# A change to a kernel

A Trainium2 kernel in raw Bass. Each change is traced through the code before it is run; then its result is given, and at the end why.

## The inputs

From the reference program:

~~~python
D_MODEL = 2048
BATCH = 1
SEQ = 256
DEPTH = 1
CHUNK = 64
Q_BLOCK = 128
MIX_WIDTH = D_MODEL
ATTN_WIDTH = MIX_WIDTH // 2
RET_WIDTH = MIX_WIDTH - ATTN_WIDTH
ATTN_HEADS = 8
HEAD_DIM = ATTN_WIDTH // ATTN_HEADS
KV_HEADS = 2
KV_WIDTH = KV_HEADS * HEAD_DIM
IDX_HEADS = 16
IDX_DIM = 64
TOPK_MAX = 256
RET_HEADS = 8
RET_DK = RET_WIDTH // RET_HEADS
RET_DV = RET_WIDTH // RET_HEADS
ROT_BASE = 10000.0
N_GROUPS = 4
EXPERTS_PER_GROUP = 8
N_EXPERTS = N_GROUPS * EXPERTS_PER_GROUP
TOP_EXPERTS = 2
EXPERT_FF = D_MODEL // 4
EPS = 1e-6
IN_SPLITS = (ATTN_WIDTH, KV_WIDTH, KV_WIDTH,
             IDX_HEADS * IDX_DIM, IDX_DIM, IDX_HEADS,
             RET_WIDTH, RET_WIDTH, RET_WIDTH, RET_WIDTH)
IN_WIDTH = sum(IN_SPLITS)
kernel_name = "hybrid_dsa_retention_hmoe"
_drawn_inputs = setup_inputs
def setup_inputs(seed: int = 0) -> dict:
    key = jax.random.key(seed)
    ks = jax.random.split(key, 16)
    f32 = jnp.float32
    def nrm(k, shape, fan_in):
        return jax.random.normal(k, shape, f32) * (fan_in ** -0.5)
    def gain(k, shape):
        return 1.0 + 0.01 * jax.random.normal(k, shape, f32)
    return {
        "x": jax.random.normal(ks[0], (BATCH, SEQ, D_MODEL), f32),
        "norm1_g": gain(ks[1], (DEPTH, D_MODEL)),
        "w_in": nrm(ks[2], (DEPTH, D_MODEL, IN_WIDTH), D_MODEL),
        "q_norm_g": gain(ks[3], (DEPTH, HEAD_DIM)),
        "k_norm_g": gain(ks[4], (DEPTH, HEAD_DIM)),
        "idx_k_ln_w": gain(ks[5], (DEPTH, IDX_DIM)),
        "idx_k_ln_b": 0.01 * jax.random.normal(ks[6], (DEPTH, IDX_DIM), f32),
        "ret_norm_g": gain(ks[7], (DEPTH, RET_WIDTH)),
        "w_out": nrm(ks[8], (DEPTH, MIX_WIDTH, D_MODEL), MIX_WIDTH),
        "norm2_g": gain(ks[9], (DEPTH, D_MODEL)),
        "w_group": nrm(ks[10], (DEPTH, D_MODEL, N_GROUPS), D_MODEL),
        "w_router": nrm(ks[11], (DEPTH, N_GROUPS, D_MODEL, EXPERTS_PER_GROUP), D_MODEL),
        "w1": nrm(ks[12], (DEPTH, N_EXPERTS, D_MODEL, EXPERT_FF), D_MODEL),
        "w3": nrm(ks[13], (DEPTH, N_EXPERTS, D_MODEL, EXPERT_FF), D_MODEL),
        "w2": nrm(ks[14], (DEPTH, N_EXPERTS, EXPERT_FF, D_MODEL), EXPERT_FF),
    }
def setup_inputs(seed=0):
    import zlib
    import numpy as np
    out = dict(_drawn_inputs(seed))
    spreads = {}
    factors = {'q_norm_g': 5.297,
     'k_norm_g': 6.074,
     'idx_k_ln_b': 4.309,
     'ret_norm_g': 4.447,
     'norm2_g': 3.047}
    for name, (base, spread) in spreads.items():
        noise = np.random.default_rng([zlib.crc32(name.encode()), seed]).standard_normal(out[name].shape)
        drawn = base * np.exp(spread * noise) if base else spread * noise
        out[name] = __import__('jax').numpy.asarray(drawn.astype(out[name].dtype))
    for name, factor in factors.items():
        out[name] = (out[name] * factor).astype(out[name].dtype)
    return out
~~~

## The kernel

This version passes the check below. Parts that the changes do not touch are left out, as marked.

~~~python
import math
from contextlib import ExitStack
import numpy as np
import concourse.bass as bass
from concourse import mybir
F32 = mybir.dt.float32
F32R = mybir.dt.float32r
I32 = mybir.dt.int32
U32 = mybir.dt.uint32
ALU = mybir.AluOpType
ACT = mybir.ActivationFunctionType
AX = mybir.AxisListType.X
P = 128
SEQ, D = 256, 2048
TH = SEQ // P
C = D // P
CHUNK = 64
HEADS, HD, KV = 8, 128, 2
# ... lines 19 to 21 left out
EXPERTS, FF = 32, 512
J = FF // P
EPS = 1e-6
IN_WIDTH = 1024 + 256 + 256 + 1024 + 64 + 16 + 4 * 1024
AQ, AK, AV, IQ, IK, IW, RQ, RK, RV, RG = 0, 1024, 1280, 1536, 2560, 2624, 2640, 3664, 4688, 5712
NB = 512
IN_BLOCKS = ([(IQ, NB), (IQ + NB, 304), (IQ + NB + 304, 288)] + [(AQ, NB), (AQ + NB, NB), (AK, NB)]
             + [(RQ + i * NB, NB) for i in range(8)])
BLOCKS = len(IN_BLOCKS)
SLOTS = 32
TEAM = P // SLOTS
TEAMS = EXPERTS // TEAM
PASSES = SEQ // SLOTS
# ... lines 35 to 37 left out
OUT_BLOCKS = D // NB
OUT_ORDER = ([(nb, e) for half in range(2) for nb in range(2) for e in range(4 * half, 4 * half + 4)]
             + [(nb, e) for nb in range(2, OUT_BLOCKS) for e in range(BLOCK_UNITS)])
UNITS = UNITS_IN + len(OUT_ORDER)
OUT_DONE = [UNITS_IN + OUT_ORDER.index((nb, BLOCK_UNITS - 1)) + 1 for nb in range(OUT_BLOCKS)]
RAW = 4
SPLIT = 4
X_PARTS = 4
X_COLS = D // X_PARTS
# ... lines 47 to 52 stand in the diff
    0, 2, 4, 24, 44, 48, 52, 68, 84, 100, 116, 132, 148, 150, 158)
LOG_GAMMA = [math.log1p(-2.0 ** (-5 - h)) for h in range(HEADS)]
def chunk_slot(k):
    return (k + 8) % RING
def chunk_landed(k):
    return 16 * (k // RING + 1)
def build(nc, x, norm1_g, w_in, q_norm_g, k_norm_g, idx_k_ln_w, idx_k_ln_b, ret_norm_g, w_out,
          norm2_g, w_group, w_router, w1, w3, w2, consts, out):
    ctx = ExitStack()
    with ctx:
        def sb(name, shape, dt=F32):
            return ctx.enter_context(nc.sbuf_tensor(name, shape, dt))
        def sem(name):
            return ctx.enter_context(nc.semaphore(name))
        base = (nc.sbuf_base + 31) // 32 * 32
        ring = sb("ring", [P, RING, 2048])
        zT_hi, zT_lo, w_hi, w_lo = (
            nc.alloc_sbuf_tensor_at(name, [P, 4096], F32R, offset=base + i * 4 * 4096)
            for i, name in enumerate(("zT_hi", "zT_lo", "w_hi", "w_lo")))
        xs = sb("xs", [P, TH, D])
# ... lines 73 to 84 left out
        ps = ctx.enter_context(nc.psum_tensor("ps", [P, 8, 512], F32))
        proj = flat[:, :].rearrange("p (t n) -> p t n", t=TH)
        ident = const[:, IDENT:IDENT + P]
        before = const[:, BEFORE:BEFORE + P]
# ... lines 89 to 92 left out
        g2_row = flat[:, RV:RV + D]
# ... lines 94 to 113 left out
        def mixedT(c, n=1):
            base = (IN_WIDTH if c >= 4 else 0) + (c % 4) * SEQ
            return flat[:, base:base + n * SEQ]
# ... lines 117 to 131 left out
        sel = flat[:, rb + 1552:rb + 1616].rearrange("p (t e) -> p t e", t=TH)
        posm = flat[:, rb + 1616:rb + 1680].rearrange("p (t e) -> p t e", t=TH)
        h_e = flat[:, 0:2048].rearrange("p (c s) -> p c s", c=C)
        y_sb = flat[:, 2048:4096]
        pick_p = flat[:, 6800:7056].rearrange("p (t e s) -> p t e s", t=TH, e=TEAM)
        gate_p = flat[:, 7056:7312].rearrange("p (t e s) -> p t e s", t=TH, e=TEAM)
        gate_T = flat[:, 7312:7568]
# ... lines 139 to 145 stand in the diff
        w1_v = w1.rearrange("l e (q p c) f -> (l e) q p (c f)", q=4, c=4)
        w3_v = w3.rearrange("l e (q p c) f -> (l e) q p (c f)", q=4, c=4)
        w2_v = w2.rearrange("l e (p j) n -> (l e) p (j n)", j=J)
        landed = [sem(f"landed{i}") for i in range(RING)]
        x_in = [sem(f"x_in{i}") for i in range(X_PARTS)]
        ident_in, const_in, g1_in, gains_in = sem("ident_in"), sem("const_in"), sem("g1_in"), sem("gains_in")
        g_turned, g_ready = sem("g_turned"), sem("g_ready")
        ret_gain_in, g2_in, router_in = sem("ret_gain_in"), sem("g2_in"), sem("router_in")
        stored = sem("stored")
        ring_used = sem("ring_used")
        raw_landed = [sem(f"raw_landed{i}") for i in range(RAW)]
        hi_done, lo_done = sem("hi_done"), sem("lo_done")
        unit_used = sem("unit_used")
        z_done, z_turned = sem("z_done"), sem("z_turned")
        zT_hi_done, zT_lo_done = sem("zT_hi_done"), sem("zT_lo_done")
        zT_by_act, zT_by_dve = sem("zT_by_act"), sem("zT_by_dve")
        warmed, ssq_done, root_done, rstd_ready = sem("warmed"), sem("ssq_done"), sem("root_done"), sem("rstd_ready")
        evacuated = sem("evacuated")
        qk_ssq, qk_root, qk_done = sem("qk_ssq"), sem("qk_root"), sem("qk_done")
        qk_squared, qk_scaled = sem("qk_squared"), sem("qk_scaled")
        ik_var, ik_root = sem("ik_var"), sem("ik_root")
        eps_set = sem("eps_set")
        index_ready, rotated = sem("index_ready"), sem("rotated")
        bank_full, act_freed, dve_freed = sem("bank_full"), sem("act_freed"), sem("dve_freed")
        relu_read = sem("relu_read")
        scored, exp_done, prob_ready = sem("scored"), sem("exp_done"), sem("prob_ready")
        decay_ready, inner_ready = sem("decay_ready"), sem("inner_ready")
        ret_ssq, ret_root, ret_ready = sem("ret_ssq"), sem("ret_root"), sem("ret_ready")
        x2_done = sem("x2_done")
        ret_read, mix_hi, mix_lo, rt_hi = sem("ret_read"), sem("mix_hi"), sem("mix_lo"), sem("rt_hi")
        zT_copied, router_laid = sem("zT_copied"), sem("router_laid")
        logits_done, logits_read = sem("logits_done"), sem("logits_read")
        g_max, g_expd, e_max, e_expd = sem("g_max"), sem("g_expd"), sem("e_max"), sem("e_expd")
        sel_ready, ranks_done, flag_ready = sem("sel_ready"), sem("ranks_done"), sem("flag_ready")
        pick_ready, gather_done, h_e_ready = sem("pick_ready"), sem("gather_done"), sem("h_e_ready")
        gate_ready, gate_turned, gate_T_ready = sem("gate_ready"), sem("gate_turned"), sem("gate_T_ready")
# ... lines 182 to 187 stand in the diff
        def s(*us):
            return [("s", u, "dve") for u in us]
        def a(kind, *what):
            return [(kind, w, "act") for w in what]
        uses = a("gr", 0) + a("ik", 0) + a("iq", 0, 1, 2, 3)
        uses += a("dots", *[(0, jj, par) for jj in range(2) for par in range(2)])
        uses += a("dots", *[(1, jj, par) for jj in range(4) for par in range(2)])
# ... lines 195 to 200 left out
        number = {(kind, what): n for n, (kind, what, _) in enumerate(uses)}
# ... lines 202 to 205 left out
        def bank(kind, what):
            return ps[:, 4 + number[(kind, what)] % 4, :]
# ... lines 208 to 211 left out
        def unit(u):
            if u >= UNITS_IN:
                nb, e = OUT_ORDER[u - UNITS_IN]
                return BLOCKS + nb, (2 * e, 2 * e + 1), NB
# ... lines 216 to 219 left out
        def raw(u):
            n = 2 * unit(u)[2]
            return ring[:, 8 + u // 2 % RAW, (u % 2) * n:(u % 2 + 1) * n]
# ... lines 223 to 226 left out
        def _(sp):
            def load_x(i):
                cols = slice(i * X_COLS, (i + 1) * X_COLS)
                sp.dma_start(xs[:, :, cols], x_t[:, :, cols]).then_inc(x_in[i], 16)
            load_x(0)
            sp.dma_start(ident, consts[:, IDENT:IDENT + P]).then_inc(ident_in, 16)
            sp.dma_start(g_rows[:, :], norm1_g.rearrange("l (c p) -> (l c) p", p=P)).then_inc(g1_in, 16)
            for q in range(UNITS // 2):
# ... lines 235 to 237 left out
                if q >= RAW:
                    sp.wait_ge(lo_done, 2 * (q - RAW) + 2)
                at = ring[:, 8 + q % RAW, :]
                if 2 * q >= UNITS_IN:
                    nb, e = OUT_ORDER[2 * q - UNITS_IN]
                    src, c, col, n = w_out_v, 2 * e, nb * NB, NB
                else:
                    col, n = block_cols(q // 4)
                    src, c = w_in_v, q % 4 * 4
                sp.dma_start(at[:, 0:4 * n].rearrange("p (c n) -> p c n", c=4),
                             src[:, c:c + 4, col:col + n]).then_inc(raw_landed[q % RAW], 16)
            def load(k, src):
                sp.dma_start(ring[:, chunk_slot(k), :], src.rearrange("o p n -> (o p) n")).then_inc(landed[chunk_slot(k)], 16)
            def chunk(k, number):
                m = k % TEAM
                if k < UP_CHUNKS:
                    q, up = k // (2 * TEAM), k // TEAM % 2
                    return (w3_v if up else w1_v)[bass.ds(number * TEAM + m, 1), q]
                q = (k - UP_CHUNKS) // TEAM
                return w2_v[bass.ds(number * TEAM + m, 1), :, q * 2048:(q + 1) * 2048]
            def team(it, number):
# ... lines 259 to 269 stand in the diff
                elif k == RAW:
                    sp.wait_ge(unit_used, UNITS)
                load(k, chunk(k, 0))
# ... lines 273 to 290 stand in the diff
            for dst, src in ((gain_q, q_norm_g), (gain_k, k_norm_g), (ln_w, idx_k_ln_w), (ln_b, idx_k_ln_b)):
                pool.dma_start(dst, src.partition_broadcast(P).rearrange("p l n -> p (l n)")).then_inc(gains_in, 16)
            pool.dma_start(gr_rows[:, :], ret_norm_g.rearrange("l (h d) -> (l h) d", d=HD)).then_inc(ret_gain_in, 16)
            pool.dma_start(const[:, P:CONSTS], consts[:, P:CONSTS]).then_inc(const_in, 16)
            pool.wait_ge(gains_in, 64)
            for th in range(TH):
                pool.wait_ge(qk_scaled, th + 1)
# ... lines 298 to 303 left out
            for part, blocks in ((RQ, 8), (RK, 10)):
                pool.wait_ge(evacuated, 2 * blocks)
                for th in range(TH):
                    v = proj[:, th, part:part + 1024].rearrange("p (h a d) -> p h a d", h=HEADS, a=2)
# ... lines 308 to 316 left out
                    pool.tensor_tensor(v[:, :, 1, :], rot[:, 2], rot[:, 3], ALU.add).then_inc(rotated, 1)
# ... lines 318 to 325 left out
            pool.memset(y_sb, 0.0).then_inc(y_ready, 4)
            pool.memset(gate_T, 0.0).then_inc(gate_T_ready, 1)
        @block.scalar
        def _(act):
            def norm_root(dst, src, n, signal):
                nc.scalar.activation(dst, src, ACT.Sqrt, bias=st[:, EPS_AT:EPS_AT + 1], scale=1.0 / n).then_inc(signal, 1)
# ... lines 332 to 334 left out
            nc.scalar.copy(g_col[:, :], ps[:, 7, 0:C]).then_inc(g_ready, 1)
            act.wait_ge(g_ready, 1)
            def round_z(k):
                act.wait_ge(z_turned, k + 1)
                for c in (2 * k, 2 * k + 1):
                    nc.scalar.activation(zT_hi[:, c * 256:(c + 1) * 256], ps[:, k, c % 2 * 256:(c % 2 + 1) * 256],
                                         ACT.Copy, scale=g_col[:, c:c + 1]).then_inc(zT_hi_done, 1)
            def square_x(th):
                nc.scalar.activation(buf_b[:, th * D:(th + 1) * D], xs[:, th, :], ACT.Square,
                                     accum_out=st[:, SSQ + th:SSQ + th + 1]).then_inc(ssq_done, 1)
            def round_unit(u):
# ... lines 346 to 348 left out
                nc.scalar.copy(split(w_hi, u), raw(u)).then_inc(hi_done, 1)
            def evacuate(pos):
                col, n = block_cols(pos)
                act.wait_ge(unit_used, BLOCK_UNITS * (pos + 1))
                for th in range(TH):
                    nc.scalar.activation(proj[:, th, col:col + n], ps[:, 2 * (pos % 2) + th, 0:n],
                                         ACT.Silu if col >= RG else ACT.Copy,
                                         scale=st[:, RSTD + th:RSTD + th + 1]).then_inc(evacuated, 1)
            def take(kind, what, dst, extra=None, func=None):
                act.wait_ge(bank_full, number[(kind, what)] + 1)
                if extra is not None:
                    act.wait_ge(*extra)
                src = bank(kind, what)
                src = src[:, 0:dst.shape[-1]] if len(dst.shape) == 2 else src
                if func is None:
                    nc.scalar.copy(dst, src).then_inc(act_freed, 1)
                else:
                    nc.scalar.activation(dst, src, func).then_inc(act_freed, 1)
# ... lines 367 to 381 left out
            def take_pt(*us):
                for u in us:
                    if u >= 2:
                        act.wait_ge(bank_full, number[("o", u - 2)] + 1)
                    take("pt", u, p_t[:, u % 2, 0:2 * width(units[u][0])])
            def take_o(*us):
                for u in us:
                    th, pr = units[u]
                    act.wait_ge(bank_full, number[("o", u)] + 1)
                    nc.scalar.copy(mixedT(2 * pr, 2).rearrange("p (h t) -> p h t", h=2)[:, :, th * P:(th + 1) * P],
# ... lines 392 to 398 left out
            def square_x2(nb):
                for th in range(TH):
                    act.wait_ge(x2_done, 2 * nb + th + 1)
                    i = 2 * nb + th
                    nc.scalar.activation(sq_x2[:, :], xs[:, th, nb * NB:(nb + 1) * NB], ACT.Square,
                                         accum_out=st[:, SSQ2 + i:SSQ2 + i + 1]).then_inc(ssq_done, 1)
                    act.wait_ge(ssq_done, TH + i + 1)
            def copy_zT(nb):
                for th in range(TH):
                    act.wait_ge(z_turned, 8 + 2 * nb + th + 1)
                    nc.scalar.copy(zT_part(nb, th), ps[:, 6 + th, :].rearrange("p (c t) -> p c t", c=4)).then_inc(zT_copied, 1)
            for u in range(UNITS):
# ... lines 411 to 417 left out
                if u == 7:
                    act.wait_ge(ssq_done, TH)
                    act.wait_ge(warmed, 1)
                    norm_root(st[:, RSTD:RSTD + TH], st[:, SSQ:SSQ + TH], D, root_done)
# ... lines 422 to 483 left out
                if u in (107, 109):
                    for k in range(u - 107, u - 105):
                        act.wait_ge(bank_full, number[("ro", k)] + 1)
# ... lines 487 to 490 left out
                        nc.scalar.copy(proj[:, :, RQ + col:RQ + col + 2 * HD].rearrange("p t (h d) -> p h t d", h=2),
                                       o).then_inc(act_freed, 1)
                if u == UNITS_IN - 1:
                    for i in range(4):
                        act.wait_ge(act_freed, freed(number[("o", 7)])[1])
                        act.wait_ge(unit_used, UNITS_IN - 4)
                        nc.scalar.copy(zT_hi[:, i * 512:(i + 1) * 512], mixedT(2 * i, 2)).then_inc(mix_hi, 1)
# ... lines 498 to 500 left out
                if u == 120:
                    for k in range(4):
                        act.wait_ge(bank_full, number[("rt", k)] + 1)
# ... lines 504 to 515 left out
            norm_root(st[:, RSTD2:RSTD2 + TH], st[:, RSTD2:RSTD2 + TH], D, root_done)
# ... lines 517 to 519 left out
                                     accum_out=small[:, th, 1:2]).then_inc(g_expd, 1)
            for th in range(TH):
                act.wait_ge(e_max, th + 1)
                nc.scalar.activation(small[:, th, 3:4], top8[:, th, 1, 1:2], ACT.Exp,
                                     bias=small[:, th, 2:3]).then_inc(e_expd, 1)
            def gathered(g):
                for j in range(4):
                    act.wait_ge(gather_done, g * 4 + (j + 1))
# ... lines 528 to 555 stand in the diff
            def ordered(ins):
                order[0] += 1
                ins.then_inc(dve_order, 1)
                v.wait_ge(dve_order, order[0])
            V = nc.vector
            V.memset(st[:, EPS_AT:EPS_AT + 1], EPS).then_inc(eps_set, 1)
            def gained(g, th, q0, q1):
                V.tensor_tensor(z[:, th, :].rearrange("p (c q) -> p c q", c=C)[:, :, q0:q1],
                                xs[:, th, 16 * q0:16 * q1].rearrange("p (q c) -> p c q", c=C),
                                g[:, 16 * q0:16 * q1].rearrange("p (q c) -> p c q", c=C), ALU.mult).then_inc(z_done, 1)
            v.wait_ge(g_ready, 1)
            def rest_z(k):
                v.wait_ge(zT_hi_done, 2 * k + 2)
                for c in (2 * k, 2 * k + 1):
                    V.scalar_tensor_tensor(zT_lo[:, c * 256:(c + 1) * 256], ps[:, k, c % 2 * 256:(c % 2 + 1) * 256],
# ... lines 571 to 578 left out
            def centre_ik():
                v.wait_ge(evacuated, 6)
                ordered(V.tensor_reduce(st[:, MU:MU + 2], ik, AX, ALU.add))
# ... lines 582 to 585 left out
                V.tensor_reduce(st[:, MU + 2:MU + 4], sq_i, AX, ALU.add).then_inc(ik_var, 1)
                v.wait_ge(ik_var, 1)
                ordered(V.tensor_scalar(iw, iw, IH ** -0.5 * ID ** -0.5, None, ALU.mult))
            def finish_ik():
# ... lines 590 to 592 left out
                for th in range(TH):
                    ordered(V.scalar_tensor_tensor(ik[:, th], ik[:, th], st[:, VAR + th:VAR + th + 1], ln_w,
                                                   ALU.mult, ALU.mult))
                    V.tensor_tensor(ik_dup[:, th, 0:ID], ik[:, th], ln_b, ALU.add)
                    V.tensor_tensor(ik_dup[:, th, ID:2 * ID], ik[:, th], ln_b, ALU.add).then_inc(index_ready, 1)
                ordered(V.memset(score, 0.0))
            def qk_squares(th):
                v.wait_ge(qk_squared, th + 1)
                V.tensor_reduce(st[:, QKS + heads * th:QKS + heads * (th + 1)],
                                sq[:, th, :].rearrange("p (h d) -> p h d", d=HD), AX, ALU.add).then_inc(qk_ssq, 1)
            def qk_scale(th):
# ... lines 604 to 606 left out
                part = proj[:, th, AQ:AV].rearrange("p (h d) -> p h d", d=HD)
                r = st[:, QKR + heads * th:QKR + heads * (th + 1)]
                V.tensor_tensor(part, part, r.unsqueeze(2).broadcast_to([P, heads, HD]), ALU.mult).then_inc(qk_scaled, 1)
            dots = [(th, jj, par) for th, jn in ((0, 2), (1, 4)) for jj in range(jn) for par in range(2)]
            def index_scores(*ns):
                for n in ns:
                    th, jj, par = dots[n]
                    w, per = width(th), NB // width(th)
                    v.wait_ge(act_freed, freed(number[("dots", dots[n])])[1])
                    for i in range(per):
                        head = 2 * (per * jj + i) + par
                        ins = V.scalar_tensor_tensor(score[:, th, 0:w], relu[:, n % 4, i * w:(i + 1) * w],
                                                     proj[:, th, IW + head:IW + head + 1], score[:, th, 0:w],
                                                     ALU.mult, ALU.add)
# ... lines 621 to 643 left out
            def scores(*us):
                for u in us:
                    th = units[u][0]
                    w = width(th)
                    v.wait_ge(bank_full, number[("s", u)] + 1)
                    if u >= 4:
                        v.wait_ge(bank_full, number[("pt", u - 4)] + 1)
                    p_u = prob[:, u % 4, :, 0:w]
                    V.scalar_tensor_tensor(p_u, bank("s", u).rearrange("p (h s) -> p h s", h=2)[:, :, 0:w], HD ** -0.5,
                                           bias[:, th, 0:w].unsqueeze(1).broadcast_to([P, 2, w]),
                                           ALU.mult, ALU.add).then_inc(dve_freed, 1)
                    v.wait_ge(dve_freed, freed(number[("s", u)])[1])
# ... lines 656 to 666 left out
            def inners(*hs):
                for hh in hs:
                    v.wait_ge(decay_ready, hh + 1)
                    v.wait_ge(bank_full, number[("rs", hh)] + 1)
# ... lines 671 to 677 left out
            def ret_squares(th):
                v.wait_ge(ret_read, 4)
                V.tensor_reduce(st[:, RETS + 8 * th:RETS + 8 * th + 8], sq_r[:, th, :].rearrange("p (h d) -> p h d", d=HD),
                                AX, ALU.add).then_inc(ret_ssq, 1)
            def ret_scale(th):
                if th == 0:
                    v.wait_ge(ret_root, 1)
                    ordered(V.reciprocal(st[:, RETR:RETR + 16], st[:, RETR:RETR + 16]))
                    v.wait_ge(act_freed, freed(number[("ro", 3)])[1])
# ... lines 687 to 704 left out
            def add_mixed(nb, th):
                xo = xs[:, th, nb * NB:(nb + 1) * NB]
                V.tensor_tensor(xo, xo, ps[:, 2 * (nb % 2) + th, :], ALU.add).then_inc(x2_done, 1)
            def gain_x2(nb, th):
# ... lines 709 to 711 left out
                cols = slice(nb * NB, (nb + 1) * NB)
                V.tensor_tensor(z[:, th, cols].rearrange("p (c q) -> p c q", c=4),
                                xs[:, th, cols].rearrange("p (q c) -> p c q", c=4),
                                g2_row[:, cols].rearrange("p (q c) -> p c q", c=4), ALU.mult).then_inc(z_done, 1)
# ... lines 716 to 799 left out
            V.tensor_reduce(st[:, RSTD2:RSTD2 + TH], st[:, SSQ2:SSQ2 + 2 * OUT_BLOCKS].rearrange("p (b t) -> p t b", t=TH), AX,
                            ALU.add).then_inc(rstd_ready, 1)
# ... lines 802 to 804 left out
            for th in range(TH):
                last = V.tensor_scalar(logit[:, th, :], ps[:, 4 + th, 0:36], st[:, RSTD2 + th:RSTD2 + th + 1],
# ... lines 807 to 820 left out
            for th in range(TH):
                last = V.tensor_reduce(e_sel[:, th], pick[:, th].rearrange("p g n -> p n g"), AX, ALU.add)
# ... lines 823 to 832 left out
            V.tensor_tensor(cs[:, :, 1, :], oh[:, :, 1, :], oh[:, :, 2, :], ALU.add)
            v.wait_ge(g_expd, 2)
            v.wait_ge(e_expd, 2)
            ordered(V.tensor_scalar(small[:, :, 4:5], small[:, :, 3:4], 1.0, None, ALU.add))
# ... lines 837 to 839 left out
            for th in range(TH):
                ordered(V.tensor_scalar(cs[:, th, 0, :], oh[:, th, 1, :], small[:, th, 5:6], None, ALU.mult))
                ordered(V.scalar_tensor_tensor(cs[:, th, 0, :], oh[:, th, 2, :], small[:, th, 6:7], cs[:, th, 0, :],
                                               ALU.mult, ALU.add))
# ... lines 844 to 850 left out
            ordered(V.tensor_scalar(posm, ps[:, 1, 0:64].rearrange("p (t e) -> p t e", t=TH), 1.0, None, ALU.add))
            ordered(V.tensor_tensor(posm, posm, sel, ALU.mult))
            ordered(V.tensor_scalar(posm, posm, -1.0, None, ALU.add))
            ordered(V.tensor_reduce(small[:, 0, 7:8], ps[:, 1, 64:96], AX, ALU.max))
            V.tensor_scalar(flag[:, :], small[:, 0, 7:8], float(SLOTS), None, ALU.is_gt).then_inc(flag_ready, 1)
            v.sem_inc(added, 8)
            v.sem_inc(gate_turned, 1)
            def slots(src, g):
                pass_, number = (g >> 3) & (PASSES - 1), g & (TEAMS - 1)
                it = iota[:, bass.ds(pass_ * SLOTS, SLOTS)].unsqueeze(1).unsqueeze(1).broadcast_to([P, TH, TEAM, SLOTS])
                col = src[:, :, bass.ds(number * TEAM, TEAM)].unsqueeze(3).broadcast_to([P, TH, TEAM, SLOTS])
                return it, col
            rstd2 = st[:, RSTD2:RSTD2 + TH].unsqueeze(2).unsqueeze(3).broadcast_to([P, TH, TEAM, SLOTS])
            def pick_tokens(g):
                it, col = slots(posm, g)
                V.tensor_tensor(pick_p, col, it, ALU.is_equal).then_inc(pick_raw, 1)
                v.wait_ge(pick_raw, g + 1)
                V.tensor_tensor(pick_p, pick_p, rstd2, ALU.mult).then_inc(pick_ready, 1)
            pick_tokens(0)
            def team(it, more=True):
                v.wait_ge(gate_turned, it + 1)
                i, col = slots(posm, it)
                V.tensor_tensor(gate_p, col, i, ALU.is_equal).then_inc(pick_step, 1)
                v.wait_ge(pick_step, it + 1)
                V.tensor_tensor(gate_p, gate_p, slots(comb, it)[1], ALU.mult).then_inc(gate_ready, 1)
                v.wait_ge(gather_done, it * 4 + 4)
                if more:
                    pick_tokens(it + 1)
                add_scattered(it)
                v.wait_ge(e_done, it + 1)
                V.tensor_scalar(e_sb, e_sb, 1.0, None, ALU.add).then_inc(silu_step, 1)
                v.wait_ge(silu_step, it * 3 + 1)
                V.reciprocal(e_sb, e_sb).then_inc(silu_step, 1)
                v.wait_ge(silu_step, it * 3 + 2)
                V.tensor_tensor(e_sb, e_sb, ps[:, 0, :], ALU.mult).then_inc(silu_step, 1)
                v.wait_ge(silu_step, it * 3 + 3)
                V.tensor_tensor(hm.rearrange("p (j q) -> p j q", j=J), e_sb.rearrange("p (q j) -> p j q", j=J),
                                ps[:, 1, :].rearrange("p (q j) -> p j q", j=J), ALU.mult).then_inc(hm_ready, 1)
            def add_scattered(it):
                for s in range(8):
                    v.wait_ge(scattered, it * 8 + (s + 1))
# ... lines 892 to 910 stand in the diff
            def turn_x(k):
                pe.wait_ge(x_in[k // 2], 16)
                if k == 7:
                    pe.wait_ge(g_ready, 1)
                for cc in range(2):
                    for th in range(TH):
                        c = 2 * k + cc
                        last = nc.tensor.transpose(ps[:, k, (2 * cc + th) * P:(2 * cc + th + 1) * P],
                                                   xs[:, th, c * P:(c + 1) * P], ident)
# ... lines 920 to 922 left out
            nc.tensor.transpose(ps[:, 7, 0:C], g_rows[:, :], const[0:C, IDENT:IDENT + C]).then_inc(g_turned, 1)
# ... lines 924 to 927 left out
            def project(u):
# ... lines 929 to 931 left out
                elif u % BLOCK_UNITS == 0:
                    if 1 < pos < BLOCKS:
                        pe.wait_ge(evacuated, TH * (pos - 1))
                if u >= UNITS_IN:
# ... lines 936 to 943 left out
                    else:
                        k = (chunks[0] - HEADS) // 2
                        pe.wait_ge(*freed(number[("rt", k)]))
                pe.wait_ge(lo_done, u + 1)
                for i, c in enumerate(chunks):
                    wh = split(w_hi, u)[:, i * n:(i + 1) * n]
                    wl = split(w_lo, u)[:, i * n:(i + 1) * n]
                    for th in range(TH):
                        b = ps[:, 2 * (pos % 2) + th, 0:n]
                        t = slice(th * P, (th + 1) * P)
                        mm(b, zh[:, c, t], wh, start=(c == 0), stop=False)
                        mm(b, zh[:, c, t], wl, start=False, stop=False)
                        last = mm(b, zl[:, c, t], wh, start=False, stop=(c == C - 1))
                last.then_inc(unit_used, 1)
            def fill(kind, what):
                n = number[(kind, what)]
                if n >= 4:
                    pe.wait_ge(*freed(n - 4))
                return ps[:, 4 + n % 4, :]
            def turn(kind, what, pieces):
                b = fill(kind, what)
                for i, piece in enumerate(pieces):
# ... lines 966 to 968 left out
            def head_pair(part, k):
                return [proj[:, th, part + hh * HD:part + (hh + 1) * HD] for hh in (2 * k, 2 * k + 1) for th in range(TH)]
            def dots(th, *jjs):
                w = width(th)
                per = NB // w
                for jj in jjs:
                    pe.wait_ge(*freed(number[("iq", (per * jj + per - 1) // 2)]))
                    banks = [fill("dots", (th, jj, par)) for par in range(2)]
                    for i in range(per):
                        for par in range(2):
                            rows = slice(ID * par, ID * par + ID)
                            last = mm(banks[par][:, i * w:(i + 1) * w], iqT[rows, per * jj + i, th * P:(th + 1) * P],
                                      ikT[rows, 0:w], start=True, stop=True)
                    last.then_inc(bank_full, 2)
            def scores(*us):
                for u in us:
                    th, pr = units[u]
                    pe.wait_ge(*freed(number[("aq", pr)]))
                    b = fill("s", u)
                    for k in range(2):
                        last = mm(b[:, k * 256:k * 256 + width(th)], aqT[:, 2 * pr + k, th * P:(th + 1) * P],
# ... lines 990 to 1001 left out
            def attend(*us):
                for u in us:
                    th, pr = units[u]
                    b = fill("o", u)
                    pe.wait_ge(*freed(number[("pt", u)]))
                    for k in range(2):
                        for sh in range(th + 1):
                            i = k * (th + 1) + sh
                            last = mm(b[:, k * P:(k + 1) * P], proj[:, sh, AV + (pr // 2) * HD:AV + (pr // 2 + 1) * HD],
                                      p_t[:, u % 2, i * P:(i + 1) * P], start=(sh == 0), stop=(sh == th))
                    last.then_inc(bank_full, 1)
            def ret_scores(*hs):
                for hh in hs:
                    b = fill("rs", hh)
                    mm(b[:, 0:256], rkT[:, hh, 0:P], rqT[:, hh, :], start=True, stop=True)
                    mm(b[:, 256:384], rkT[:, hh, P:2 * P], rqT[:, hh, P:2 * P], start=True, stop=True).then_inc(bank_full, 1)
            def retain(*ks):
                for k in ks:
                    b = fill("ro", k)
                    pe.wait_ge(inner_ready, 2 * k + 2)
                    for i in range(2):
                        s_h = inner[:, 2 * k + i, :]
                        rv = [proj[:, th, RV + (2 * k + i) * HD:RV + (2 * k + i + 1) * HD] for th in range(TH)]
                        mm(b[:, i * 256:i * 256 + P], s_h[:, 0:P], rv[0], start=True, stop=True)
# ... lines 1026 to 1037 left out
            def logits(nb):
                for th in range(TH):
# ... lines 1040 to 1042 left out
                    for cc in range(4):
                        c = 4 * nb + cc
                        last = mm(ps[:, 4 + th, 0:36], zT[:, c, th * P:(th + 1) * P], gates_w[:, c, :],
                                  start=(c == 0), stop=(c == C - 1))
                return last
            for u in range(UNITS):
# ... lines 1049 to 1053 left out
                for nb in range(OUT_BLOCKS - 1):
                    if u == OUT_DONE[nb] + 5:
                        if nb == 0:
                            pe.wait_ge(*freed(number[("rt", 3)]))
# ... lines 1058 to 1111 left out
                if u == 98:
                    pe.wait_ge(*freed(number[("rk", 3)]))
# ... lines 1114 to 1121 left out
            mm(ps[:, 1, 0:32], before, sel[:, 0, :], start=True, stop=True)
            mm(ps[:, 1, 32:64], ones, sel[:, 0, :], start=True, stop=False)
            mm(ps[:, 1, 32:64], before, sel[:, 1, :], start=False, stop=True)
            mm(ps[:, 1, 64:96], ones, sel[:, 0, :], start=True, stop=False)
            mm(ps[:, 1, 64:96], ones, sel[:, 1, :], start=False, stop=True).then_inc(ranks_done, 1)
            def gather(g, waits):
                pe.wait_ge(pick_ready, g + 1)
                for j in range(4):
                    waits(j)
                    for c in range(4 * j, 4 * j + 4):
                        for th in range(TH):
                            last = mm(ps[:, 2 + j % 2, (c % 4) * P:(c % 4 + 1) * P], z[:, th, c * P:(c + 1) * P],
                                      pick_p[:, th].rearrange("p e s -> p (e s)"), start=(th == 0), stop=(th == TH - 1))
                    last.then_inc(gather_done, 1)
            def wait_copied(base):
                def waits(j):
                    if j >= 2:
                        pe.wait_ge(h_e_ready, base + (j - 1))
                return waits
            gather(0, wait_copied(0))
            def scatter(it):
                pe.wait_ge(y_ready, it * 4 + 4)
                pe.wait_ge(gate_T_ready, it + 1)
                for s in range(8):
                    if s >= 2:
                        pe.wait_ge(added, it * 8 + (8 + s - 1))
                    th, n = s // 4, s % 4
                    mm(ps[:, 3 - s % 2, :], gate_T[:, th * P:(th + 1) * P], y_sb[:, n * NB:(n + 1) * NB],
                       start=True, stop=True).then_inc(scattered, 1)
            def landed_now(it, n):
# ... lines 1152 to 1158 stand in the diff
                        w = [landed_now(it, (2 * q + up) * TEAM + m) for m in range(TEAM)]
                        for cc in range(4):
                            c = 4 * q + cc
                            for m in range(TEAM):
                                part = slice(SLOTS * m, SLOTS * (m + 1))
                                last = mm(ps[part, up, :], h_e[:, c, part], w[m][:, cc * NB:(cc + 1) * NB],
                                          start=(c == 0), stop=(c == C - 1))
# ... lines 1166 to 1194 stand in the diff
                            part = slice(SLOTS * m, SLOTS * (m + 1))
# ... lines 1196 to 1231 stand in the diff
    t[:, IDENT:IDENT + P] = np.eye(P)
    t[:, BEFORE:BEFORE + P] = p[:, None] < p[None, :]
    t[:, ONES:ONES + P] = 1.0
    inv = np.float32(1.0) / (np.float32(10000.0) ** np.linspace(0.0, 1.0, HD // 2, dtype=np.float32))
    ang = (np.arange(SEQ, dtype=np.float32)[:, None] * inv[None, :]).astype(np.float32)
    for th in range(TH):
        a = ang[th * P:(th + 1) * P]
# ... lines 1239 to 1246 left out
def kernel(**inputs):
# ... lines 1248 to 1253 left out
    out = nc.dram_tensor("out_dram", [1, SEQ, D], F32, kind="ExternalOutput").ap()
# ... lines 1255 to 1257 left out
~~~

## The check

Each version is built for the chip and then run in the instruction-level simulator with its race detector on. The run must end, and the outputs must be finite and agree with the reference within bounds. A version can fail by a data race, a semaphore race, a deadlock, NaN or inf, wrong values, a read of memory that it has not written, or a refusal by the build. The simulator fills memory that was never written with NaN and refuses most reads of bytes that still belong to an earlier tile.

## Change 1, to the kernel above

~~~diff
--- before.py
+++ after.py
@@ -47,6 +47,8 @@
 RING = 12
 UP_CHUNKS, DOWN_CHUNKS = 8 * TEAM, 4 * TEAM
 TEAM_CHUNKS = UP_CHUNKS + DOWN_CHUNKS
+LAST_GROUP = TEAM_CHUNKS - TEAM
+LAST_PIECES = [(0, 2), (2, 1), (3, 1)]
 IDENT, BEFORE, ONES, COS, SIN, REL, IOTA = 0, 128, 256, 384, 512, 640, 896
 CONSTS = IOTA + SEQ
 SSQ, RSTD, QKS, QKR, MU, VAR, M8, NEG, SUM, RCP, RETS, RETR, EPS_AT, SSQ2, RSTD2 = (
@@ -139,7 +141,7 @@
         e_sb = flat[:, 7568:8080]
         hm = flat[:, 8080:8592]
         hm_T = flat[:, 8592:9104].rearrange("p (j s) -> p j s", j=J)
-        out_v = out.rearrange("b (t p) d -> (b t) p d", p=P)
+        out_t = out.rearrange("b (t p) d -> p (b t) d", p=P)
         x_t = x.rearrange("b (t p) d -> p (b t) d", p=P)
         w_in_v = w_in.rearrange("l (c p) n -> p (l c) n", p=P)
         w_out_v = w_out.rearrange("l (c p) n -> p (l c) n", p=P)
@@ -182,6 +184,7 @@
         e_done, silu_step, hm_ready, hm_turned, hm_T_ready = (
             sem("e_done"), sem("silu_step"), sem("hm_ready"), sem("hm_turned"), sem("hm_T_ready"))
         y_ready, scattered, added = sem("y_ready"), sem("scattered"), sem("added")
+        y_whole, piece_in = sem("y_whole"), [sem(f"piece_in{i}") for i in range(len(LAST_PIECES))]
         pick_step, pick_raw = sem("pick_step"), sem("pick_raw")
         dve_order, act_order, pool_order = sem("dve_order"), sem("act_order"), sem("pool_order")
         units = [(th, pair) for th in range(TH) for pair in range(HEADS // 2)]
@@ -259,11 +262,23 @@
                 for k in range(TEAM_CHUNKS):
                     sp.wait_ge(ring_used, it * TEAM_CHUNKS + (k - RING + 1))
                     load(k, chunk(k, number))
-            def store(base):
-                for i in range(4):
-                    sp.wait_ge(added, base + 2 * i + 2)
-                    th, cols = i // 2, slice(i % 2 * 1024, (i % 2 + 1) * 1024)
-                    sp.dma_start(out_v[th][:, cols], xs[:, th, cols]).then_inc(stored, 16)
+            def last_team(it):
+                for k in range(LAST_GROUP):
+                    sp.wait_ge(ring_used, it * TEAM_CHUNKS + (k - RING + 1))
+                    load(k, chunk(k, TEAMS - 1))
+                for i, (n, count) in enumerate(LAST_PIECES):
+                    cols = slice(n * NB, (n + count) * NB)
+                    for m in range(TEAM):
+                        k = LAST_GROUP + m
+                        if n == 0:
+                            sp.wait_ge(ring_used, it * TEAM_CHUNKS + (k - RING + 1))
+                        src = w2_v[(TEAMS - 1) * TEAM + m]
+                        sp.dma_start(ring[:, chunk_slot(k), cols],
+                                     src[:, (J - 1) * D + n * NB:(J - 1) * D + (n + count) * NB]).then_inc(piece_in[i], 16)
+                for i, (n, count) in enumerate(LAST_PIECES):
+                    sp.wait_ge(added, it * 8 + (16 + TH * (n + count)))
+                    cols = slice(n * NB, (n + count) * NB)
+                    sp.dma_start(out_t[:, :, cols], xs[:, :, cols]).then_inc(stored, 16)
             for k in range(RING):
                 if k < RAW:
                     sp.wait_ge(lo_done, UNITS - 2 * (RAW - 1 - k))
@@ -273,18 +288,21 @@
             for k in range(RING, TEAM_CHUNKS):
                 sp.wait_ge(ring_used, k - RING + 1)
                 load(k, chunk(k, 0))
-            with sp.Fori(1, TEAMS) as it:
+            with sp.Fori(1, TEAMS - 1) as it:
                 team(it, it)
             sp.wait_ge(flag_ready, 1)
             over = sp.value_load(flag[0:1, 0:1], min_val=0, max_val=1)
             with sp.If(over > 0):
-                with sp.Fori(1, PASSES) as pass_:
+                team(TEAMS - 1, TEAMS - 1)
+                with sp.Fori(1, PASSES - 1) as pass_:
                     with sp.Fori(0, TEAMS) as number:
                         team(pass_ * TEAMS + number, number)
-                store(8 * (PASSES * TEAMS + 1))
+                with sp.Fori(0, TEAMS - 1) as number:
+                    team(number + (PASSES - 1) * TEAMS, number)
+                last_team(PASSES * TEAMS - 1)
             with sp.Else():
-                store(8 * (TEAMS + 1))
-            sp.wait_ge(stored, 16 * 4)
+                last_team(TEAMS - 1)
+            sp.wait_ge(stored, 16 * len(LAST_PIECES))
         @block.gpsimd
         def _(pool):
             pool.wait_ge(z_turned, 8)
@@ -528,28 +546,37 @@
                     nc.scalar.copy(h_e[:, 4 * j:4 * j + 4, :].rearrange("p c s -> p (c s)"),
                                    ps[:, 2 + j % 2, :]).then_inc(h_e_ready, 1)
             gathered(0)
-            def team(it, more=True):
+            def activate(it):
                 act.wait_ge(ring_used, it * TEAM_CHUNKS + UP_CHUNKS)
                 nc.scalar.activation(e_sb, ps[:, 0, :], ACT.Exp, scale=-1.0).then_inc(e_done, 1)
-                if more:
-                    gathered(it + 1)
+            def turned(it):
                 act.wait_ge(hm_turned, it + 1)
                 nc.scalar.copy(hm_T.rearrange("p j s -> p (j s)"), ps[:, 2, :]).then_inc(hm_T_ready, 1)
                 act.wait_ge(gate_turned, it + 2)
                 nc.scalar.copy(gate_T, ps[:, 3, 0:2 * P]).then_inc(gate_T_ready, 1)
+            def team(it):
+                activate(it)
+                gathered(it + 1)
+                turned(it)
                 act.wait_ge(ring_used, it * TEAM_CHUNKS + TEAM_CHUNKS)
                 for n in range(4):
                     nc.scalar.copy(y_sb[:, n * NB:(n + 1) * NB], ps[:, 4 + n, :]).then_inc(y_ready, 1)
+            def last_team(it):
+                activate(it)
+                turned(it)
+                for n in range(4):
+                    act.wait_ge(y_whole, n + 1)
+                    nc.scalar.copy(y_sb[:, n * NB:(n + 1) * NB], ps[:, 4 + n, :]).then_inc(y_ready, 1)
             with act.Fori(0, TEAMS - 1) as it:
                 team(it)
-            team(TEAMS - 1, more=False)
             act.wait_ge(flag_ready, 1)
             over = act.value_load(flag[0:1, 0:1], min_val=0, max_val=1)
             with act.If(over > 0):
-                gathered(TEAMS)
-                with act.Fori(TEAMS, PASSES * TEAMS - 1) as it:
+                with act.Fori(TEAMS - 1, PASSES * TEAMS - 1) as it:
                     team(it)
-                team(PASSES * TEAMS - 1, more=False)
+                last_team(PASSES * TEAMS - 1)
+            with act.Else():
+                last_team(TEAMS - 1)
         @block.vector
         def _(v):
             order = [0]
@@ -892,19 +919,23 @@
                     th, n = s // 4, s % 4
                     xo = xs[:, th, n * NB:(n + 1) * NB]
                     V.tensor_tensor(xo, xo, ps[:, 3 - s % 2, :], ALU.add).then_inc(added, 1)
+            def last_team(it):
+                team(it, more=False)
+                for s in range(8):
+                    v.wait_ge(scattered, it * 8 + (8 + s + 1))
+                    n, th = s // TH, s % TH
+                    xo = xs[:, th, n * NB:(n + 1) * NB]
+                    V.tensor_tensor(xo, xo, ps[:, 3 - s % 2, :], ALU.add).then_inc(added, 1)
             with v.Fori(0, TEAMS - 1) as it:
                 team(it)
-            team(TEAMS - 1, more=False)
             v.wait_ge(flag_ready, 1)
             over = v.value_load(flag[0:1, 0:1], min_val=0, max_val=1)
             with v.If(over > 0):
-                pick_tokens(TEAMS)
-                with v.Fori(TEAMS, PASSES * TEAMS - 1) as it:
+                with v.Fori(TEAMS - 1, PASSES * TEAMS - 1) as it:
                     team(it)
-                team(PASSES * TEAMS - 1, more=False)
-                add_scattered(PASSES * TEAMS)
+                last_team(PASSES * TEAMS - 1)
             with v.Else():
-                add_scattered(TEAMS)
+                last_team(TEAMS - 1)
         @block.tensor
         def _(pe):
             mm = nc.tensor.matmul
@@ -1152,7 +1183,7 @@
                 k = n
                 pe.wait_ge(landed[chunk_slot(k)], it * (16 * TEAM_CHUNKS // RING) + chunk_landed(k))
                 return ring[:, chunk_slot(k), :]
-            def team(it, more=True):
+            def up(it):
                 pe.wait_ge(h_e_ready, it * 4 + 4)
                 for q in range(4):
                     for up in range(2):
@@ -1166,29 +1197,19 @@
                         last.then_inc(ring_used, TEAM)
                     if q == 1:
                         scatter(it)
-                def waits(j):
-                    if j < 2:
-                        pe.wait_ge(added, it * 8 + (16 - j))
-                    else:
-                        pe.wait_ge(h_e_ready, it * 4 + (4 + j - 1))
-                if more:
-                    gather(it + 1, waits)
-                    pe.wait_ge(h_e_ready, it * 4 + 7)
-                else:
-                    pe.wait_ge(added, it * 8 + 16)
+            def turn_hm(it):
                 pe.wait_ge(hm_ready, it + 1)
                 for j in range(J):
                     last = nc.tensor.transpose(ps[:, 2, j * P:(j + 1) * P], hm[:, j * P:(j + 1) * P], ident)
                 last.then_inc(hm_turned, 1)
-                if more:
-                    pe.wait_ge(h_e_ready, it * 4 + 8)
+            def turn_gate(it):
                 pe.wait_ge(gate_ready, it + 1)
                 for th in range(TH):
                     last = nc.tensor.transpose(ps[:, 3, th * P:(th + 1) * P],
                                                gate_p[:, th].rearrange("p e s -> p (e s)"), ident)
                 last.then_inc(gate_turned, 1)
-                pe.wait_ge(hm_T_ready, it + 1)
-                for j in range(J):
+            def down(it, js):
+                for j in js:
                     w = [landed_now(it, UP_CHUNKS + TEAM * j + m) for m in range(TEAM)]
                     for n in range(4):
                         for m in range(TEAM):
@@ -1196,36 +1217,54 @@
                             last = mm(ps[part, 4 + n, :], hm_T[:, j, part], w[m][:, n * NB:(n + 1) * NB],
                                       start=(j == 0), stop=(j == J - 1))
                     last.then_inc(ring_used, TEAM)
+            def team(it):
+                up(it)
+                def waits(j):
+                    if j < 2:
+                        pe.wait_ge(added, it * 8 + (16 - j))
+                    else:
+                        pe.wait_ge(h_e_ready, it * 4 + (4 + j - 1))
+                gather(it + 1, waits)
+                pe.wait_ge(h_e_ready, it * 4 + 7)
+                turn_hm(it)
+                pe.wait_ge(h_e_ready, it * 4 + 8)
+                turn_gate(it)
+                pe.wait_ge(hm_T_ready, it + 1)
+                down(it, range(J))
+            def last_team(it):
+                up(it)
+                pe.wait_ge(added, it * 8 + 16)
+                turn_hm(it)
+                turn_gate(it)
+                pe.wait_ge(hm_T_ready, it + 1)
+                down(it, range(J - 1))
+                pe.wait_ge(gate_T_ready, it + 2)
+                for i, (n0, count) in enumerate(LAST_PIECES):
+                    pe.wait_ge(piece_in[i], 16 * TEAM)
+                    for n in range(n0, n0 + count):
+                        for m in range(TEAM):
+                            part = slice(SLOTS * m, SLOTS * (m + 1))
+                            last = mm(ps[part, 4 + n, :], hm_T[:, J - 1, part],
+                                      ring[:, chunk_slot(LAST_GROUP + m), n * NB:(n + 1) * NB], start=False, stop=True)
+                        last.then_inc(y_whole, 1)
+                    for n in range(n0, n0 + count):
+                        pe.wait_ge(y_ready, it * 4 + (4 + n + 1))
+                        for th in range(TH):
+                            s = TH * n + th
+                            if s >= 2:
+                                pe.wait_ge(added, it * 8 + (16 + s - 1))
+                            mm(ps[:, 3 - s % 2, :], gate_T[:, th * P:(th + 1) * P], y_sb[:, n * NB:(n + 1) * NB],
+                               start=True, stop=True).then_inc(scattered, 1)
             with pe.Fori(0, TEAMS - 1) as it:
                 team(it)
-            team(TEAMS - 1, more=False)
-            def last_scatter(it):
-                pe.wait_ge(y_ready, it * 4 + 4)
-                pe.wait_ge(gate_T_ready, it + 1)
-                pe.wait_ge(added, it * 8 + 8)
-                for s in range(8):
-                    if s >= 2:
-                        pe.wait_ge(added, it * 8 + (8 + s - 1))
-                    th, n = s // 4, s % 4
-                    mm(ps[:, 3 - s % 2, :], gate_T[:, th * P:(th + 1) * P], y_sb[:, n * NB:(n + 1) * NB],
-                       start=True, stop=True).then_inc(scattered, 1)
             pe.wait_ge(flag_ready, 1)
             over = pe.value_load(flag[0:1, 0:1], min_val=0, max_val=1)
             with pe.If(over > 0):
-                def waits(j):
-                    if j == 0:
-                        pe.wait_ge(added, TEAMS * 8 + 8)
-                    elif j == 1:
-                        pe.wait_ge(gate_T_ready, TEAMS + 1)
-                    else:
-                        pe.wait_ge(h_e_ready, TEAMS * 4 + (j - 1))
-                gather(TEAMS, waits)
-                with pe.Fori(TEAMS, PASSES * TEAMS - 1) as it:
+                with pe.Fori(TEAMS - 1, PASSES * TEAMS - 1) as it:
                     team(it)
-                team(PASSES * TEAMS - 1, more=False)
-                last_scatter(PASSES * TEAMS)
+                last_team(PASSES * TEAMS - 1)
             with pe.Else():
-                last_scatter(TEAMS)
+                last_team(TEAMS - 1)
 def constants():
     t = np.zeros((P, CONSTS), np.float32)
     p = np.arange(P)
~~~

### Trace

1. The hunks in order.
   - Constants: `LAST_GROUP` = 48 - 4 = 44, and `LAST_PIECES` covers 512-column blocks 0-1, 2 and 3.
   - `out_v` becomes `out_t`, partition first.
   - Semaphores: `y_whole` and three `piece_in`.
   - SP: `store` becomes `last_team`, which loads 44 whole chunks, then the last four in column pieces, then makes three stores. The loops are re-cut.
   - ACT: `team` is split, and `last_team` copies banks 4-7 on `y_whole`.
   - DVE: `last_team` adds in (n, th) order.
   - PE: `team` is split. `last_team` runs the last down group by pieces and interleaves the final scatter in banks 2 and 3.

2. Do the SP ring slots still match? `chunk_slot(k)` is (k+8)%12 and 48 is a multiple of 12. Chunks 44..47 take slots 4..7, last used by chunks 32..35.
   - At it=7 the wait `ring_used, it * TEAM_CHUNKS + (k - RING + 1)` is 336+33 for k=44 and 336+36 for k=47.
   - PE increments by 4 per group, so 336+36 arrives only after `down` j=0 has read chunks 32..35.
   - Pieces 1 and 2 skip the wait, but the same SP queue passed it before issuing piece 0. The old readers are done.

3. Are the piece bytes the right ones? `w2_v` per expert is [128, 4*2048]. The whole chunk 44+m was columns 3*2048 to 4*2048. A piece takes `(J - 1) * D + n * NB` and writes ring columns n*512 onward: 0..1023, 1024..1535, 1536..2047. PE reads `ring[:, chunk_slot(LAST_GROUP + m), n * NB:(n + 1) * NB]`, the same columns. Expert (7*4+m) equals `number*TEAM+m` with number 7. Source and destination widths are 1024, 512 and 512.

4. Can a partial completion satisfy `piece_in`? Each `piece_in[i]` receives four DMAs of 16, total 64, and PE waits `16 * TEAM` = 64. The Trainium skill's DMA page warns about intermediate values when two DMAs share a semaphore; here only the full total of everything ever posted is awaited. `down(it, range(J - 1))` waits `landed` only for chunks 32..43, all loaded by `load`, so the absent `landed` increments of 44..47 are not awaited.

5. Does anyone still wait for the missing `ring_used` increments? In `last_team` PE gives 32 + 12 = 44. ACT's `activate` waits it*48+32, and its wait for 48 exists only in `team`. SP's largest wait is it*48+36. No wait is stranded.

6. PSUM accumulation in banks 4..7: `down` j=0 has start=True for each n and each 32-partition part m, and j=1,2 accumulate. The piece matmul has `start=False, stop=True`. Does a scatter clear it in between? Scatter `start=True` goes to banks 3 and 2 only. The Trainium skill's PSUM page limits the clear to the bank and quadrants written, so partial sums for n=2 and 3 survive the first scatters.

7. ACT against PE on banks 4..7. `last.then_inc(y_whole, 1)` stands after the m loop, once per n, so it runs 1, 2 | 3 | 4. ACT waits n+1 and reads bank 4+n; PE never writes that bank again. While ACT reads bank 4, PE may write bank 5, a different bank. In-order matmul completion makes the last part's increment cover all four parts.

8. ACT writes `y_sb` while an old scatter may read it? `activate(it)` waited for all `up` groups, and `scatter(it)` was issued at q == 1 before the later groups whose matmuls carry that count. The old reads of `y_sb` are complete. `gate_T` is overwritten after `gate_turned, it + 2`, later still on PE.

9. Scatter counts at it=7.
   - `y_ready` is 4 from Pool plus 4 per finished team: 32 on entry. The PE wait `it * 4 + (4 + n + 1)` is 33..36, given one by one by ACT.
   - `gate_T_ready` is 1 + 7 on entry and 9 after `turned`; the wait it+2 = 9.
   - `added` starts at 8 by `sem_inc`, and is 72 after `add_scattered(7)`; the wait `it * 8 + 16` = 72.
   - For s=2 the wait is 73, meaning add 0 has read bank 3. For s=7 it is 78, adds 0..5 done; the reused bank 2 was last read by add 5.
   - s=0 and s=1 have no new `added` wait. Bank 3 was last read by ACT's `gate_T` copy, covered by count 9; bank 2 by the `hm_T` copy, covered by `hm_T_ready` it+1.

10. DVE side: `scattered` is 64 after `scatter(7)`. `it * 8 + (8 + s + 1)` is 65..72. `n, th = s // TH, s % TH` matches PE's `s = TH * n + th`, and both use bank 3 - s%2. The older scatter keeps s//4, s%4 on both engines. Is the second add on an `xs` block ordered after the first? PE's scatter follows its wait for 72, and DVE waits for that scatter.

11. Circular wait? PE on piece 0 issues n=0,1, then waits y_ready 33; ACT needs only `y_whole` 1. DVE's last loop comes after `hm_ready`, which PE already consumed. Piece loads need only j=0. SP stores come after every load. The chain moves forward each time.

12. Stores: SP waits `it*8 + 16 + TH*(n+count)`: 76, 78, 80. Adds s=0..3 are blocks 0-1 in both halves, s=4,5 block 2, s=6,7 block 3. `xs[:, :, cols]` and `out_t[:, :, cols]` are both [128, 2, width], the pattern of `x_t`. Final wait 48 equals three stores of 16. DVE adds overlap other columns only.

13. Moving the branch earlier. With the flag clear, SP runs teams 1..6 in the loop and team 7 in `last_team`; the others run 0..6, then 7. Team 6 on each engine gathers, picks and copies h_e for 7, so `h_e_ready` is 32 for `up(7)`. With the flag set, SP runs 7, then 8..55, then 56..62, then 63. The others loop 7..62, then 63, with gathering done in `team`. `flag_ready` is raised before team 0 on DVE, so earlier reads wait on nothing new.

14. `turn_hm` in `last_team` writes bank 2 after added 72 and after `h_e_ready` 32; `turn_gate` writes bank 3 under the same two waits. DVE's silu reads of banks 0 and 1 precede `hm_ready`, and nothing rewrites those banks afterwards. Visible semaphore declarations total roughly a hundred with the four new ones, below the 256 on the core, of which some are reserved. No SBUF buffer is added. The local `up` loop variable inside `def up` shadows harmlessly.

15. Weighing: no fault survives. The riskiest new access is the unguarded-looking scatter s=0 into bank 3 beside the ACT copy of `gate_T`, closed by `pe.wait_ge(gate_T_ready, it + 2)`. Next come the piece loads into slots 4..7, closed by the n == 0 `ring_used` wait. The forecast is a pass; the remaining doubt lies in omitted lines.

Verdict before the run: it passes the check (chance of passing: 92 in 100).

### Result

The version passed the check. It also gave the right result on a Trainium2 chip.

## Why change 1 passed

A near version failed with a semaphore race:

~~~text
SemaphoreRace: PE (I-6946) waits for semaphore $104 landed4 >= 512, which can be met by SP (I-1143) (incremented it to 512) and also by SP (I-1154) (incremented it to 544): on hardware the wait may pass after either.
~~~

From that version to this one:

~~~diff
--- before.py
+++ after.py
@@ -185,5 +185,5 @@
             sem("e_done"), sem("silu_step"), sem("hm_ready"), sem("hm_turned"), sem("hm_T_ready"))
         y_ready, scattered, added = sem("y_ready"), sem("scattered"), sem("added")
-        y_whole = sem("y_whole")
+        y_whole, piece_in = sem("y_whole"), [sem(f"piece_in{i}") for i in range(len(LAST_PIECES))]
         pick_step, pick_raw = sem("pick_step"), sem("pick_raw")
         dve_order, act_order, pool_order = sem("dve_order"), sem("act_order"), sem("pool_order")
@@ -267,5 +267,5 @@
                     sp.wait_ge(ring_used, it * TEAM_CHUNKS + (k - RING + 1))
                     load(k, chunk(k, TEAMS - 1))
-                for n, count in LAST_PIECES:
+                for i, (n, count) in enumerate(LAST_PIECES):
                     cols = slice(n * NB, (n + count) * NB)
                     for m in range(TEAM):
@@ -275,5 +275,5 @@
                         src = w2_v[(TEAMS - 1) * TEAM + m]
                         sp.dma_start(ring[:, chunk_slot(k), cols],
-                                     src[:, (J - 1) * D + n * NB:(J - 1) * D + (n + count) * NB]).then_inc(landed[chunk_slot(k)], 16)
+                                     src[:, (J - 1) * D + n * NB:(J - 1) * D + (n + count) * NB]).then_inc(piece_in[i], 16)
                 for i, (n, count) in enumerate(LAST_PIECES):
                     sp.wait_ge(added, it * 8 + (16 + TH * (n + count)))
@@ -294,6 +294,10 @@
             over = sp.value_load(flag[0:1, 0:1], min_val=0, max_val=1)
             with sp.If(over > 0):
-                with sp.Fori(TEAMS - 1, PASSES * TEAMS - 1) as it:
-                    team(it, it & (TEAMS - 1))
+                team(TEAMS - 1, TEAMS - 1)
+                with sp.Fori(1, PASSES - 1) as pass_:
+                    with sp.Fori(0, TEAMS) as number:
+                        team(pass_ * TEAMS + number, number)
+                with sp.Fori(0, TEAMS - 1) as number:
+                    team(number + (PASSES - 1) * TEAMS, number)
                 last_team(PASSES * TEAMS - 1)
             with sp.Else():
@@ -1237,7 +1241,5 @@
                 pe.wait_ge(gate_T_ready, it + 2)
                 for i, (n0, count) in enumerate(LAST_PIECES):
-                    for m in range(TEAM):
-                        k = LAST_GROUP + m
-                        pe.wait_ge(landed[chunk_slot(k)], it * (16 * TEAM_CHUNKS // RING) + (chunk_landed(k) + 16 * i))
+                    pe.wait_ge(piece_in[i], 16 * TEAM)
                     for n in range(n0, n0 + count):
                         for m in range(TEAM):
~~~

The easiest place to break was the completion count of the split last chunks: three DMAs fill different columns of one ring slot. In the near version all three raised `landed[chunk_slot(k)]`. For chunk 44 that is slot 4. At it=7 the count before the pieces is 496, and the pieces carry it to 512, 528 and 544. PE waited for 512 for piece 0, and the message names SP increments to 512 and to 544 as both able to meet that wait.

The rule, from the message and the Trainium skill's DMA page: a DMA's 16 arrives in parts, so DMAs in flight on one semaphore can fill an earlier DMA's threshold before its data has landed.

This version has `.then_inc(piece_in[i], 16)`, and PE waits `pe.wait_ge(piece_in[i], 16 * TEAM)`. Each `piece_in[i]` gets exactly four DMAs, total 64. Only one branch's `last_team` runs, so 64 means all four have landed and no later piece can contribute. Slot reuse is kept safe by the n == 0 wait on `ring_used`: for k=47 it is it*48+36, reached after the first down group has read chunks 32..35.

The trace in hindsight. Step 4 decided it: four DMAs of 16 per `piece_in[i]`, awaited only at the full 64, with `landed` no longer awaited for chunks 44..47. The recounts agree: slots 4..7, `ring_used` 44 from the last team, `added` 72 then 73 to 78 on PE, stores at 76, 78 and 80, `scattered` 65..72. The simulator pass and the separate chip run settle the doubt over omitted lines for the given inputs. Neither says whether the overflow branch, traced in step 13, was taken; a run of it is not shown.

To carry over. When one load is split into pieces consumed separately, check that each piece, or each group awaited together, has its own semaphore and is awaited only at the full total posted to it, or that every increment its wait does not count is ordered after that wait or after the increments it counts; intermediate thresholds on a semaphore shared by DMAs in flight without such an order do not prove that the earlier piece has landed.
